# A change to a kernel

A Trainium2 kernel in raw Bass for eight cores. Each change is traced through the code before it is run; then its result is given, and at the end why.

## The inputs

From the reference program:

~~~python
D_MODEL = 1024
BATCH = 8
SEQ = 2048
DEPTH = 2
DEC_BATCH = 128
DEC_SEQ = 1
PAST_LEN = 16384
PAGE_SIZE = 128
N_MIXERS = 2
N_CONV_LAYERS = (DEPTH + 1) // 2
N_GMLP_LAYERS = DEPTH // 2
CONV_WIDTH = 31
CONV_CTX = CONV_WIDTH - 1
GMLP_CHUNK = 128
GMLP_WIDTH = 2 * D_MODEL
GMLP_GROUPS = 8
GMLP_GROUP_DIM = GMLP_WIDTH // GMLP_GROUPS
D_FF = -(-8 * D_MODEL // (3 * 256)) * 256
EPS = 1e-6
kernel_name = "hybrid_conformer_conv_chunk_gmlp_adaln_step"
def setup_inputs(seed: int = 0) -> dict:
    key = jax.random.key(seed)
    ks = iter(jax.random.split(key, 40))
    f32 = jnp.float32
    nrm = lambda shape, s: jax.random.normal(next(ks), shape, f32) * s
    gain = lambda shape: 1.0 + nrm(shape, 0.02)
    D, E, F, C, G = D_MODEL, GMLP_WIDTH, D_FF, GMLP_CHUNK, GMLP_GROUPS
    NA, NB = N_CONV_LAYERS, N_GMLP_LAYERS
    return {
        "x_prompt": nrm((BATCH, SEQ, D), 1.0),
        "x_sample": nrm((DEC_BATCH, DEC_SEQ, D), 1.0),
        "c_prompt": nrm((BATCH, D), 1.0),
        "c_sample": nrm((DEC_BATCH, D), 1.0),
        "state_conv": nrm((NA, DEC_BATCH, CONV_CTX, D), 0.5),
        "w_ada": nrm((DEPTH, D, 6 * D), 0.5 * D ** -0.5),
        "b_ada": nrm((DEPTH, 6 * D), 0.02),
        "norm_mix_g": gain((DEPTH, D)),
        "norm_ffn_g": gain((DEPTH, D)),
        "final_norm_g": gain((D,)),
        "conv_w_pw1": nrm((NA, D, 2 * D), D ** -0.5),
        "conv_b_pw1": nrm((NA, 2 * D), 0.02),
        "conv_w_dw": nrm((NA, CONV_WIDTH, D), CONV_WIDTH ** -0.5),
        "conv_b_dw": nrm((NA, D), 0.02),
        "conv_ln_g": gain((NA, D)),
        "conv_ln_b": nrm((NA, D), 0.02),
        "conv_w_pw2": nrm((NA, D, D), D ** -0.5),
        "conv_b_pw2": nrm((NA, D), 0.02),
        "gmlp_w_in": nrm((NB, D, 2 * E), D ** -0.5),
        "gmlp_b_in": nrm((NB, 2 * E), 0.02),
        "gmlp_ln_g": gain((NB, E)),
        "gmlp_ln_b": nrm((NB, E), 0.02),
        "gmlp_w_s": nrm((NB, G, C, C), C ** -0.5),
        "gmlp_b_s": gain((NB, G, C)),
        "gmlp_w_out": nrm((NB, E, D), E ** -0.5),
        "gmlp_b_out": nrm((NB, D), 0.02),
        "ffn_w_gate": nrm((DEPTH, D, F), D ** -0.5),
        "ffn_w_up": nrm((DEPTH, D, F), D ** -0.5),
        "ffn_w_down": nrm((DEPTH, F, D), F ** -0.5),
    }
~~~

## The kernel

This version passes the check below. Parts that the changes do not touch are left out, as marked.

~~~python
import contextlib
import numpy as np
import concourse.bass as bass
import concourse.mybir as mybir
from concourse.bass_utils import run_bass_kernel_spmd
F32 = mybir.dt.float32
BF16 = mybir.dt.bfloat16
I32 = mybir.dt.int32
AF = mybir.ActivationFunctionType
ALU = mybir.AluOpType
AX = mybir.AxisListType
NCORES = 8
D = 1024
KC = 8
SEQ = 2048
NT = 512
NTI = 4
NS = 16
E = 2048
EC = 16
FF = 2816
FCH = 22
CW = 31
CTX = 30
EPS = 1e-6
SLOT = 4096
NSLOT = 6
UNIT_CHUNKS = (4, 4, 4, 2, 4, 4)
NU = len(UNIT_CHUNKS)
PP_LAYOUT = [('nmg0', 8), ('nmg1', 8), ('nfg0', 8), ('nfg1', 8), ('fng', 8), ('bada0', 48), ('bada1', 48),
# ... lines 31 to 33 left out
PP_OFF = {}
# ... lines 35 to 38 left out
NPP = _o
NX = NS
SUBS = ((0, 0, 248, NX), (0, 248, 264, 0), (1, 0, NT, 0), (2, 0, NT, 0), (3, 0, NT, 0))
NSUB = len(SUBS)
LASTSUB = (1, 2, 3, 4)
def width(sub):
    return SUBS[sub][2] + SUBS[sub][3]
class Count:
    def __init__(self, known):
        self.sem = None
        self.n = 0
        self.known = known
        self.seen = {}
    def did(self, *key):
        self.n += 1
        self.seen[key] = self.n
        return self.sem, 1
    def landed(self, *key):
        self.n += 16
        self.seen[key] = self.n
        return self.sem, 16
    def mark(self, *key):
        self.seen[key] = self.n
    def at(self, *key):
        assert not self.known or key in self.known, key
        return self.sem, self.known.get(key, 1)
    def all(self):
        return self.sem, max(self.known.values(), default=1)
class Lane:
    def __init__(self, engine):
        self.engine = engine
        self.past = {}
    def wait_ge(self, sem, value):
        if self.past.get(sem.name, 0) < value:
            self.past[sem.name] = value
            self.engine.wait_ge(sem, value)
NORMS = {}
for _t in range(NTI):
    NORMS['c', _t] = dict(l=0, half=1, dst=8 * (_t % 2), rs=78.25, tm=(80.25, 82.25), chunks=False)
    NORMS['f', _t] = dict(l=0, half=2, dst=(16, 0, 8, 24.25)[_t], rs=(24.5, 74.5, 74.5, 74.5)[_t],
                          tm=((26.5, 30.5), (76.5, 80.5), (76.5, 82.5), (76.5, 82.5))[_t], chunks=False)
    NORMS['g', _t] = dict(l=1, half=1, dst=33.5 if _t % 2 == 0 else 0, rs=71.5, tm=(73.5,), chunks=True)
    NORMS['h', _t] = dict(l=1, half=2, dst=(8, 33.5, 16.25, 24.25)[_t], rs=71.5, tm=(73.5,), chunks=False)
def weight_plan():
    def unit(l, u):
        return [('g', l, u), ('u', l, u), ('d', l, u)]
# ... lines 85 to 102 left out
class Background:
    def __init__(self):
        self.q = []
    def add(self, tag, gen):
        self.q.append((tag, gen))
    def step(self, n=1):
        for _ in range(n):
            while self.q:
                if next(self.q[0][1], self) is self:
                    self.q.pop(0)
                    continue
                break
    def finish(self, tag):
        while any(t == tag for t, _ in self.q):
            for _ in self.q[0][1]:
                pass
            self.q.pop(0)
def stages():
    out = []
    emit = out.append
    bank_n = [0, 0]
    kept = set()
    bg = Background()
    def bank():
        while True:
            b = bank_n[0] % 8
            bank_n[0] += 1
            if b not in kept:
                return b
    plan = weight_plan()
    slots = [(k, None) for k in range(NSLOT)]
    where = {}
    def pump(n=99):
        while plan and slots and n:
            n -= 1
            k, old = slots.pop(0)
            key = plan.pop(0)
            where[key] = k
            emit(('load', key, k, old))
    def free(key):
        emit(('free', key))
        slots.append((where[key], key))
        pump()
    def steps(g, n):
        for _ in range(n):
            next(g, None)
    def norm(nid):
        lag = len(NORMS[nid]['tm'])
        for a in (0, 4):
            emit(('nsq', nid, a))
            yield
        yield
        if nid in (('g', 1), ('h', 1), ('h', 2), ('h', 3)):
            yield
            yield
        emit(('nsum', nid, bank()))
        yield
        emit(('nrs', nid))
        yield
        for c in range(KC):
            if c >= lag:
                emit(('nfin', nid, c - lag))
            emit(('nst', nid, c))
            yield
        for c in range(KC - lag, KC):
            emit(('nfin', nid, c))
    def final(t):
        for a in (0, 4):
            emit(('fsq', t, a))
            yield
        yield
        emit(('fsum', t, bank()))
        yield
        emit(('frs', t))
        yield
        for c in range(KC):
            emit(('fout', t, c))
            if c % 2 == 1:
                yield
    def sample_norm(nid):
        emit(('snsq', nid))
        yield
        yield
        emit(('sn', nid, bank()))
        yield
    def ada(l, j, h, b=None):
        emit(('ada', l, j, h, bank() if b is None else b))
        free(('ada', l, j, h))
        emit(('adat', l, j, h))
    def ffn_tile(l, u, sub, hid, place, tick):
        n = UNIT_CHUNKS[u]
        for hc in range(n):
            emit(('gu', l, u, sub, hc, bank(), bank(), hid, place))
            tick()
            if (l, u, sub, hc) == (1, NU - 1, NSUB - 1, 1):
                bg.step(1)
        if u == NU - 1 and sub == NSUB - 1:
            free(('g', l, u))
            free(('u', l, u))
            if l == 1:
                bg.finish(('fin', NTI - 2))
                emit(('lstart',))
                for h, m0 in ((0, 0), (0, 4), (1, 0)):
                    emit(('ldn', h, m0, [bank() for _ in range(4)], hid))
                emit(('lsum', 0, bank()))
                emit(('lrs', 0))
                emit(('ldn', 1, 4, [bank() for _ in range(4)], hid))
                emit(('lout', 0))
                emit(('lsum', 1, bank()))
# ... lines 212 to 214 left out
        for m0 in (0, 4):
            banks = [bank() for _ in range(4)]
            emit(('dn', l, u, sub, m0, banks, hid))
            for mi in range(4):
                emit(('dnx', l, u, sub, m0 + mi, banks[mi], hid))
                if mi % 2 == 1:
                    tick()
    def ffn_phase(l, before=None, halves=(), last=None, done=()):
        it = 0
        for u in range(NU):
            if before is not None:
                before(u)
            lastu = u == NU - 1
            for sub in range(NSUB):
                t = SUBS[sub][0]
                if u == 0 and sub not in done:
                    bg.finish(('f' if l == 0 else 'h', t))
                if lastu and sub > 1 and last is not None:
                    last(t - 1)
                if u > 0 or sub not in done:
                    ffn_tile(l, u, sub, it % 2, 1, lambda: bg.step(1 if sub < 2 else 2))
                it += 1
                if t in (1, 2) and 2 * u + t - 1 < len(halves):
                    ada(*halves[2 * u + t - 1])
            for k in ('d',) if lastu else ('g', 'u', 'd'):
                free((k, l, u))
        if last is not None and l == 0:
            last(NTI - 1)
    def z_tile(t):
        for j in range(KC):
            emit(('z', t, j, bank(), bank()))
            yield
    un = [0]
    def taps(p):
        emit(('u', p, un[0] % 4))
        un[0] += 1
# ... lines 251 to 269 left out
        def silu(c):
            emit(('silu', h, c))
            if c == 3:
                emit(('back', h, 0))
# ... lines 274 to 280 left out
    def finish_half(h):
        emit(('back', h, 1))
        emit(('again', h))
    def e_tile(t):
        for m in range(KC):
            emit(('e', t, m, bank()))
            yield
# ... lines 288 to 320 left out
    for _ in n0:
# ... lines 322 to 334 left out
    for j, (n, m) in enumerate(((2, 0), (1, 0), (2, 1), (2, 1), (2, 1), (2, 1), (2, 1), (1, 1))):
# ... lines 336 to 340 left out
        if j in (5, 7):
            ada(*halves.pop(0))
    bg.finish(('c', 2))
    steps(c0, 2)
    bg.add(('c', 3), norm(('c', 3)))
# ... lines 346 to 352 left out
    steps(sg, 9)
    bg.finish(('c', 3))
    for _ in c0:
        pass
# ... lines 357 to 366 left out
    for _ in ln0:
# ... lines 368 to 390 left out
    for _ in c1:
        pass
    for _ in f0:
# ... lines 394 to 399 left out
    def tick():
        steps(f1, 1)
        if ticks[0] in (3, 5, 7, 8, 9, 11, 12, 13, 14):
            steps(ln1, 1)
        ticks[0] += 1
    ffn_tile(0, 0, 0, 0, 0, tick)
    ffn_tile(0, 0, 1, 1, 0, tick)
    for _ in ln1:
        pass
    finish_half(1)
    emit(('cssc',))
    ffn_tile(0, 0, 2, 0, 0, lambda: None)
    f2, f3 = norm(('f', 2)), norm(('f', 3))
    e2 = e_tile(2)
    steps(e2, 5)
    steps(f2, 1)
    for _ in e2:
        pass
    steps(f2, 1)
    e3 = e_tile(3)
    for n in (0, 3, 3, 3, 3, 0, 0, 0):
        steps(e3, 1)
        steps(f2, n)
    bg.add(('f', 2), f2)
    steps(f3, 2)
    bg.add(('f', 3), f3)
    for h in range(2):
        free(('pw2', h))
    def before(u):
        if 1 <= u <= 3:
            emit(('gset', u - 1, bank(), bank()) if u == 3 else ('gset', u - 1))
    def last0(t):
        if t in (0, 1):
            bg.add(('g', t), norm(('g', t)))
    ffn_phase(0, before, [(1, j, h) for j in range(5) for h in (0, 1)], last0, (0, 1, 2))
    bg.finish(('g', 0))
    def bank4():
        g = bank_n[1] % 2
        bank_n[1] += 1
        return 4 * g
    def v_tile(t):
        for q in range(4):
            emit(('v', t, q, bank4()))
            if t == 1 and q in (1, 2):
                ada(1, 5, q - 1, (bank_n[1] % 2) * 4 + 3)
    sbank = 7
    def u_tile(t):
        n = [0]
        if t == 0:
            kept.add(sbank)
        for c in range(EC):
            first = [cc for cc in range(c, min(c + (4 if t == 0 and c == 0 else 2), c // 4 * 4 + 4))]
            if c % 4 == 0:
                ub = {}
            for cc in first:
                if cc not in ub:
                    ub[cc] = bank()
                    emit(('ug', t, cc, ub[cc]))
            if t == 0 and c == 0:
                emit(('sv', sbank))
            emit(('um', t, c, ub[c], bank(), n[0] % 2))
            n[0] += 1
            if t == 0 and c == 2:
                sb = bank(), bank()
                emit(('svp', *sb))
            if t == 0 and c == 5:
                emit(('svn', *sb))
            if t == 0 and c == 13:
                emit(('svm',))
# ... lines 469 to 476 left out
    def o_tile(t):
        ob = [bank(), bank()]
        if t == NTI - 1:
            for m in range(2):
                emit(('oa', t, m, ob[m]))
        for m in range(KC):
            emit(('o', t, m, ob[m] if m < 2 else bank()))
            if t == 0 and m % 2 == 1:
                emit(('so', m // 2, bank()))
            if m % 2 == 1:
                free(('wo', t, m // 2))
            bg.step(2 if t < NTI - 1 else 1)
    for _ in sample_norm('g'):
        pass
    v_tile(0)
    for t in range(NTI):
        if t == 3:
            bg.finish(('h', 0))
            bg.add(('h', 1), norm(('h', 1)))
        u_tile(t)
        if t + 1 < NTI:
            bg.finish(('g', t + 1))
            v_tile(t + 1)
            if t + 2 == NTI:
# ... lines 501 to 507 left out
        else:
            bg.finish(('h', 1))
            bg.add(('h', 2), norm(('h', 2)))
        o_tile(t)
    bg.add(('h', 3), norm(('h', 3)))
    def last1(t):
        if t == 1:
            emit(('sfsq',))
            emit(('sfin', bank()))
        bg.add(('fin', t), final(t))
    ffn_phase(1, last=last1)
    return out
def build_program():
    first = lay_program(None)[1]
    return lay_program(first)[0]
def lay_program(known):
    nc = bass.Bass("TRN2", target_bir_lowering=False)
    def din(name, shape):
        return nc.dram_tensor(name, list(shape), F32, kind="ExternalInput").ap()
    def dout(name, shape):
        return nc.dram_tensor(name, list(shape), F32, kind="ExternalOutput").ap()
    def scratch(name, shape):
        return nc.dram_tensor(name, list(shape), BF16, kind="Internal").ap()
    xp_d = din("xp", [NTI, 128, KC, NT])
    xs_d = din("xs", [128, KC, NS])
    cin_d = din("cin", [128, KC, 1 + NS])
# ... lines 534 to 557 left out
    ZD = [scratch("scr_z%d" % t, [128, 4, KC, 136]) for t in range(NTI)]
    BD = [scratch("scr_b%d" % k, [128, 4, 1024]) for k in range(4)]
    SCR = {(n, h): scratch("scr_%s%d" % (n, h), [128, 4096]) for n in ('wu', 'wo') for h in range(4)}
    def sb(name, shape, dt=F32):
        return nc.alloc_sbuf_tensor(name, list(shape), dt)
    X = sb("X", [128, KC, SEQ])
    XS = sb("XS", [128, KC, NS])[:, :, :]
    PP = sb("PP", [128, NPP])
    ONES = sb("ONESB", [128, 128], BF16)[:, :]
    CS = sb("CS", [128, KC, 1 + NS], BF16)[:, :, :]
    MOD = sb("MOD0", [128, 6, KC, 1 + NS])
    DER = sb("DER0", [128, 3, KC, 1 + NS])
    ZS = sb("ZS", [128, KC, NS])[:, :, :]
    VF = sb("VFs", [128, EC, NS])[:, :, :]
    ST2 = sb("ST2", [128, 3 * NS])
    HB1 = sb("HB1", [128, 8])
    ZL = sb("ZL", [128, KC, 32])
    WORK = (nc.sbuf_base + 31) // 32 * 32
    WEND = nc.sbuf_usable_end // 32 * 32
    TEMP = WEND - WORK - NSLOT * SLOT * 2
    PS = nc.alloc_psum_tensor("PS", [128, 8, 512], F32)
    made = {}
    def at(name, kb, shape, dt=F32):
        lo = int(kb * 1024)
        size = int(np.prod(shape[1:])) * (4 if dt == F32 else 2)
        assert lo % 32 == 0 and lo + size <= TEMP, (name, kb)
        if (name, lo) not in made:
            v = nc.alloc_sbuf_tensor_at("%s_%d" % (name, len(made)), list(shape), dt, offset=WORK + lo)
            made[name, lo] = v[tuple(slice(None) for _ in shape)]
        return made[name, lo]
    WNAME = {'ada': 'Wada', 'pw1': 'Wpw1', 'pw2': 'Wpw2', 'g': 'Wg', 'u': 'Wu', 'd': 'Wd', 'wv': 'Wv', 'wu': 'Wgu',
# ... lines 589 to 602 left out
    ORDER = stages()
    W = {}
    SLOT_OF = {}
    for st in ORDER:
# ... lines 607 to 612 left out
    def ppc(name, c):
        o, w = PP_OFF[name]
        return PP[:, o + c:o + c + 1]
    def ppv(name):
        o, w = PP_OFF[name]
        return PP[:, o:o + w]
    def xc(t, c):
        return X[:, c, t * NT:(t + 1) * NT]
    def x3(t, a=0, b=KC):
        return X[:, a:b, t * NT:(t + 1) * NT]
    def modcol(j, c):
        return MOD[:, j, c, 0:1]
    def mods(j):
        return MOD[:, j, :, 1:1 + NS]
    def dercol(j, c):
        return DER[:, j, c, 0:1]
    def ders(j):
        return DER[:, j, :, 1:1 + NS]
    o_w = PP_OFF['wdw'][0]
    WDW = PP[:, o_w:o_w + 248].rearrange("p (c k) -> p c k", c=KC)
    CIN = at("CIN", 62.5, [128, KC, 1 + NS])
    SG = at("SG", 16, [128, NT])
    ZT = at("ZT", 20, [128, 4, KC, 136], BF16)
    ZR = [at("ZR", kb, [128, 2, 4, KC, 136], BF16) for kb in (28.5, 45.5)]
    U = [at("U", 62.5 + 2.25 * i, [128, 9, 32, 4], BF16) for i in range(4)]
    YB = [at("YB", 71.5 + 2 * i, [128, NT], BF16) for i in range(2)]
    YQ = [at("YQ", 72.5 + 2 * i, [128, NT], BF16) for i in range(2)]
    WK = at("WK", 75.5, [128, 32, 9, 4], BF16)
    DE = at("DE", 77.75, [128, 32, 4], BF16)
    OQ = at("OQ", 78, [128, 128], BF16)
    CTXF = at("CTXF", 45.5, [128, KC, NS, CTX])
    SA = at("SA", 18, [128, 2 * KC, NS])
    YS = at("YS", 19, [128, KC, NS])
    HBS = at("HBS", 19.5, [128, KC, NS], BF16)
    BBS = at("BBS", 19.75, [128, KC, NS], BF16)
    BBR = [at("BBR", kb, [128, 4, KC, 256], BF16) for kb in (28.5, 45.5)]
    BBC = [[at("BBC", kb + 8 * k, [128, 4, 4, 256], BF16) for k in range(2)] for kb in (0, 28.5)]
    LN = [[at("LN", kb, [128, 256]) for kb in kbs] for kbs in ((78.25, 79.25, 80.25), (82.5, 83.5, 78.5))]
    TT = [at("TT", 78.5 + 2 * i, [128, NT]) for i in range(2)]
    TTS = at("TTS", 82.5, [128, KC, NS])
    HID = [[at("HID", kb, [128, 4, NT], BF16) for kb in kbs] for kbs in ((62.5, 66.5), (41.5, 45.5))]
    SGT = [[at("SGT", kb, [128, NT]) for kb in kbs] for kbs in ((70.5, 72.5), (49.5, 51.5))]
    SGS = [at("SGS", kb, [128, KC, NS]) for kb in (61.5, 32.5)]
    R = at("R", 57.5, [128, EC, 128])
    ROW = R[0:2, :, :].rearrange("p c t -> p (c t)")
    WT = at("WT", 65.5, [128, 8, 128], BF16)
    BVHL = at("BVHL", 67.5, [128, E], BF16)
    TRILB = at("TRILB", 75.5, [128, 128], BF16)
    VS = [at("V", kb, [128, E]) for kb in (8, 49.5)]
    VNB = at("VNB", 16.25, [128, 4, E], BF16)
    UMS = at("UMS", 32.5, [128, EC, NS], BF16)
    VBS = at("VBS", 84.25, [128, EC, NS], BF16)
    STT = [at("ST", 33.25 + 0.125 * i, [128, 32]) for i in range(2)]
    UM = at("UM", 41.5, [128, EC, NT], BF16)
    UF = [at("Uf", 75.5 + 2 * i, [128, NT]) for i in range(2)]
    MX = [at("MX", 79.5 + 2 * i, [128, NT]) for i in range(2)]
    FRS = at("fRS", 53.5, [128, NT])
    FSQ = at("fSQ", 57.5, [128, KC, NT], BF16)
    FRH = at("fRH", 53.5, [128, 2, NT // 2])
    FSH = at("fSH", 57.5, [128, 2, KC, NT // 2], BF16)
    def norm_out(nid):
        if nid in (('f', 0), ('h', 0)):
            return hf0(nid[0])[:, :, NX:NX + NT]
        return at("H" + nid[0], NORMS[nid]['dst'], [128, KC, NT], BF16)
    def hf0(half):
        return at("H" + half, NORMS[half, 0]['dst'], [128, KC, NX + NT], BF16)
    def norm_rs(nid):
        return at("RS" + nid[0], NORMS[nid]['rs'], [128, NT])
    def norm_tm(nid, c):
        tm = NORMS[nid]['tm']
        return at("TM" + nid[0], tm[c % len(tm)], [128, NT])
    SNORM = {'c': (HBS, ST2[:, 0:NS], SA[:, 0:KC, :], 0, 0),
             'f': (hf0('f')[:, :, 0:NS], ST2[:, 0:NS], at("T3S", 83, [128, KC, NS]), 2, 3),
             'g': (at("HS", 32.25, [128, KC, NS], BF16), norm_rs(('g', 0))[:, 0:NS],
                   norm_tm(('g', 0), 0)[:, 0:KC * NS].rearrange("p (c n) -> p c n", c=KC), 0, 0),
             'h': (hf0('h')[:, :, 0:NS], norm_rs(('g', 0))[:, 0:NS],
                   norm_tm(('g', 0), 0)[:, 0:KC * NS].rearrange("p (c n) -> p c n", c=KC), 2, 3)}
    HS = SNORM['g'][0]
    def vbuf(t, q):
        return VS[q % 2 if t == 0 else 0]
    def hf(l, sub):
        t, c0, n, ns = SUBS[sub]
        half = 'f' if l == 0 else 'h'
        if t:
            return norm_out((half, t))
        return hf0(half)[:, :, NX + c0 - ns:NX + c0 + n]
    names = ['pe_done', 'act_done', 'dve_done', 'pool_done']
    names += ['slot%d' % k for k in range(NSLOT)]
    names += ['cin', 'pp', 'xs', 'wk', 'de', 'oq', 'ctx', 'zs', 'csp', 'cssc', 'wst', 'tril', 'bv', 'row', 'bs', 'gv', 'ys']
    names += ['x%d' % i for i in range(5)]
    for i in range(8):
        names += ['zout%d' % i, 'zin%d' % i, 'xagain%d' % i, 'keep%d' % i]
    for i in range(4):
        names += ['bout%d' % i, 'bin%d' % i]
    names += ['y%d' % i for i in range(20)]
    C = {n: Count((known or {}).get(n, {})) for n in names}
    PE, ACT, DVE, POOL = C['pe_done'], C['act_done'], C['dve_done'], C['pool_done']
    SLOTS = [C['slot%d' % k] for k in range(NSLOT)]
    def weights(key):
        return SLOTS[SLOT_OF[key]].at(key)
    def x_there(nid, c):
        l, t = nid
        if l == 'c':
            return C['x%d' % (c // 4)].at() if t == 0 else C['x%d' % (t + 1)].at()
        if l == 'f':
            return DVE.at('e', t, c)
        if l == 'g':
            return DVE.at('dnx', 0, NU - 1, LASTSUB[t], c)
        return DVE.at('o', t, c)
    def tensor(pe):
        empty = {}
        def fill(b, who):
            for w in empty.get(b, ()):
                pe.wait_ge(*w)
            empty[b] = who
        def group(out, pairs, start=True, stop=True):
            n = len(pairs)
            for i, (a, m) in enumerate(pairs):
                ins = pe.engine.matmul(out, lhsT=a, rhs=m, start=(start and i == 0), stop=(stop and i == n - 1))
            return ins
        for st in ORDER:
            k = st[0]
            if k == 'free':
                PE.mark('free', st[1])
            elif k == 'ada':
                _, l, j, h, b = st
                key = ('ada', l, j, h)
                fill(b, [DVE.at('mod', l, j, h)])
                pe.wait_ge(*ACT.at('cs'))
                pe.wait_ge(*weights(key))
                for m in range(4):
                    ins = group(PS[:, b, m * (1 + NS):(m + 1) * (1 + NS)],
                                [(W[key][:, kc, m * 128:(m + 1) * 128], CS[:, kc, :]) for kc in range(KC)])
                ins.then_inc(*PE.did('ada', l, j, h))
            elif k == 'nsum':
                _, nid, b = st
                H = norm_out(nid)
                fill(b, [ACT.at('nln', nid)])
                pe.wait_ge(*DVE.at('ones'))
                pe.wait_ge(*ACT.at('nsq', nid, 4))
                group(PS[:, b, :], [(ONES, H[:, c, :]) for c in range(KC)]).then_inc(*PE.did('nsum', nid))
            elif k == 'sn':
                _, s, b = st
                fill(b, [ACT.at('snln', s)])
                pe.wait_ge(*ACT.at('snsq', s))
                group(PS[:, b, 0:NS], [(ONES, SNORM[s][0][:, c, :]) for c in range(KC)]).then_inc(*PE.did('sn', s))
            elif k == 'z':
                _, t, j, bg, bv = st
                H = norm_out(('c', t))
                w = W['pw1', j // 2]
                pe.wait_ge(*weights(('pw1', j // 2)))
                fill(bg, [ACT.at('z', t, j)])
                pe.wait_ge(*ACT.at('nfin', ('c', t), KC - 1))
                o = 256 + j % 2 * 128
                group(PS[:, bg, :], [(w[:, kc, o:o + 128], H[:, kc, :]) for kc in range(KC)]).then_inc(*PE.did('zg', t, j))
                o = j % 2 * 128
                fill(bv, [DVE.at('z', t, j)])
                group(PS[:, bv, :], [(w[:, kc, o:o + 128], H[:, kc, :]) for kc in range(KC)]).then_inc(*PE.did('z', t, j))
            elif k == 'dw':
                _, h, p, b = st
                c, bb = p // 2, p % 2
                fill(b, [ACT.at('dw', h, p)])
                pe.wait_ge(*DVE.at('u', h, 2 * p + 1))
                for t in (2 * h, 2 * h + 1):
                    pe.wait_ge(*C['zin%d' % (2 * t + c // 4)].at())
                for i in range(2):
                    u = U[(2 * p + i) % 4]
                    ins = group(PS[:, b, 256 * i:256 * i + 256],
                                [(u[:, d].rearrange("p i q -> p (i q)"), ZR[h][:, :, 2 * bb + i, c, 8 - d:136 - d])
                                 for d in range(9)])
                ins.then_inc(*PE.did('dw', h, p))
            elif k == 'st':
                _, h, p = st
# ... lines 786 to 804 left out
            elif k == 'sz':
                b = st[1]
                fill(b, [DVE.at('sz')])
                pe.wait_ge(*DVE.at('sn', 'c'))
                for m in range(2 * KC):
                    w, o = W['pw1', m % 8 // 2], m // 8 * 256 + m % 2 * 128
# ... lines 811 to 813 left out
            elif k in ('sln', 'svp'):
# ... lines 815 to 818 left out
                pe.wait_ge(*DVE.at(k, 'yb'))
                group(PS[:, b1, 0:NS], [(ONES, yb[:, c, :]) for c in range(n)])
                fill(b2, [DVE.at(k, 'sums')])
                pe.wait_ge(*ACT.at(k, 'yq'))
                group(PS[:, b2, 0:NS], [(ONES, yq[:, c, :]) for c in range(n)]).then_inc(*PE.did(k))
            elif k == 'se':
                b = st[1]
# ... lines 826 to 833 left out
            elif k == 'gu':
                _, l, u, sub, hc, b1, b2, hid, place = st
                H, n = hf(l, sub), width(sub)
                wg, wu = W['g', l, u], W['u', l, u]
# ... lines 838 to 840 left out
                fill(b1, [ACT.at('sg', l, u, sub, hc)])
                pe.wait_ge(*ACT.at('nfin', (half, SUBS[sub][0]), KC - 1))
                if SUBS[sub][3]:
                    pe.wait_ge(*DVE.at('sn', half))
                group(PS[:, b1, 0:n], [(wg[:, kc, cols], H[:, kc, :]) for kc in range(KC)]).then_inc(*PE.did('g', l, u, sub, hc))
                pe.wait_ge(*weights(('u', l, u)))
                fill(b2, [DVE.at('hid', l, u, sub, hc)])
                group(PS[:, b2, 0:n], [(wu[:, kc, cols], H[:, kc, :]) for kc in range(KC)]).then_inc(*PE.did('u', l, u, sub, hc))
            elif k == 'dn':
                _, l, u, sub, m0, banks, hid = st
                n, w = UNIT_CHUNKS[u], width(sub)
                wd, hd = W['d', l, u], HID[0 if (l, u) == (0, 0) and sub < 3 else 1][hid]
                pe.wait_ge(*weights(('d', l, u)))
                for mi in range(4):
                    m = m0 + mi
                    fill(banks[mi], [DVE.at('dnx', l, u, sub, m)])
                    pe.wait_ge(*DVE.at('hid', l, u, sub, n - 2))
                    group(PS[:, banks[mi], 0:w], [(wd[:, hc, m * 128:(m + 1) * 128], hd[:, hc, 0:w]) for hc in range(n - 1)],
                          stop=False)
            elif k == 'dnx':
                _, l, u, sub, m, b, hid = st
                n, w = UNIT_CHUNKS[u], width(sub)
                wd, hd = W['d', l, u], HID[0 if (l, u) == (0, 0) and sub < 3 else 1][hid]
                pe.wait_ge(*DVE.at('hid', l, u, sub, n - 1))
                group(PS[:, b, 0:w], [(wd[:, n - 1, m * 128:(m + 1) * 128], hd[:, n - 1, 0:w])],
                      start=False).then_inc(*PE.did('dnx', l, u, sub, m))
# ... lines 867 to 874 left out
            elif k == 'v':
                _, t, q, b0 = st
                H = norm_out(('g', t))
                pe.wait_ge(*ACT.at('nfin', ('g', t), KC - 1))
                pe.wait_ge(*DVE.at('bv'))
                if (t, q) == (0, 0):
# ... lines 881 to 898 left out
            elif k == 'sv':
                b = st[1]
                pe.wait_ge(*DVE.at('sn', 'g'))
                fill(b, [DVE.at('sv'), DVE.at('sum')])
                for c in range(EC):
# ... lines 904 to 906 left out
            elif k == 'ug':
                _, t, c, b = st
                H = norm_out(('g', t))
# ... lines 910 to 956 left out
            elif k == 'fsum':
                _, t, b = st
                fill(b, [ACT.at('fln', t)])
                pe.wait_ge(*ACT.at('fsq', t, 4))
                group(PS[:, b, :], [(ONES, FSQ[:, c, :]) for c in range(KC)]).then_inc(*PE.did('fsum', t))
            elif k == 'sfin':
                b = st[1]
                fill(b, [ACT.at('sfln')])
                pe.wait_ge(*ACT.at('sfsq'))
                group(PS[:, b, 0:NS], [(ONES, FSQ[:, c, 0:NS]) for c in range(KC)]).then_inc(*PE.did('sfin'))
            elif k == 'ldn':
                _, h, m0, banks, hid = st
# ... lines 969 to 971 left out
                for mi in range(4):
                    m = m0 + mi
                    fill(banks[mi], [DVE.at('ldn', h, m)])
                    pe.wait_ge(*DVE.at('hid', 1, NU - 1, NSUB - 1, n - 1))
                    group(PS[:, banks[mi], 0:256], [(W['d', 1, NU - 1][:, hc, m * 128:(m + 1) * 128], HID[1][hid][:, hc, cols])
                                                    for hc in range(n)]).then_inc(*PE.did('ldn', h, m))
            elif k == 'lsum':
                _, h, b = st
                fill(b, [ACT.at('lln', h)])
                pe.wait_ge(*ACT.at('lsq', h, 4))
                group(PS[:, b, 0:256], [(ONES, FSH[:, h, c, :]) for c in range(KC)]).then_inc(*PE.did('lsum', h))
    def scalar(act):
        a = act.engine
        def root(rs, ps, key, scale):
            a.activation(out=rs, in_=ps, func=AF.Ln, bias=EPS, scale=scale).then_inc(*ACT.did(*key))
            act.wait_ge(*ACT.at(*key))
            return a.activation(out=rs, in_=rs, func=AF.Exp, scale=-0.5)
        for st in ORDER:
# ... lines 990 to 993 left out
            elif k == 'nsq':
# ... lines 995 to 1010 left out
                H = norm_out(nid)
                a.activation(out=H[:, c:c + 4, :], in_=x3(nid[1], c, c + 4), func=AF.Square).then_inc(*ACT.did('nsq', nid, c))
            elif k == 'nrs':
                nid = st[1]
                act.wait_ge(*PE.at('nsum', nid))
                if nid[1] > 0 and nid[0] != 'f':
                    act.wait_ge(*DVE.at('nst', (nid[0], nid[1] - 1), KC - 1))
                elif nid[0] == 'g':
                    act.wait_ge(*DVE.at('hid', 0, 0, 2, 3))
                elif nid[0] == 'h':
                    act.wait_ge(*DVE.at('sn', 'h'))
                elif nid == ('f', 1):
                    act.wait_ge(*PE.at('st', 1, 15))
# ... lines 1024 to 1026 left out
            elif k == 'nfin':
# ... lines 1028 to 1035 left out
                a.activation(out=ho, in_=hi, func=AF.Identity,
                             bias=modcol(0 if n['half'] == 1 else 3, c)).then_inc(*ACT.did('nfin', nid, c))
            elif k == 'snsq':
                s = st[1]
# ... lines 1040 to 1054 left out
            elif k == 'sn':
                _, s, b = st
                act.wait_ge(*PE.at('sn', s))
                if s == 'f':
                    act.wait_ge(*DVE.at('sln'))
# ... lines 1060 to 1083 left out
            elif k == 'ln':
                h = st[1]
                mean, rs, msq = LN[h]
                act.wait_ge(*DVE.at('lnv', h))
                a.activation(out=rs, in_=msq, func=AF.Ln, bias=EPS, scale=1.0).then_inc(*ACT.did('lnln', h))
                act.wait_ge(*ACT.at('lnln', h))
                a.activation(out=rs, in_=rs, func=AF.Exp, scale=-0.5).then_inc(*ACT.did('ln', h))
            elif k == 'silu':
                _, h, c = st
# ... lines 1093 to 1099 left out
            elif k == 'e':
# ... lines 1101 to 1106 left out
                else:
                    act.wait_ge(*DVE.at('lnc', 1, KC - 1))
                    act.wait_ge(*ACT.at('nfin', ('f', 1), KC - 1))
                act.wait_ge(*DVE.at('der', 0, 1))
                a.activation(out=TT[m % 2], in_=PS[:, b, :], func=AF.Identity, bias=dercol(1, m),
# ... lines 1112 to 1120 left out
            elif k == 'sln':
                act.wait_ge(*DVE.at('sln', 'sums'))
                root(ST2[:, NS:2 * NS], ST2[:, 2 * NS:3 * NS], ('sln', 'ln'), 1.0).then_inc(*ACT.did('sln', 'rs'))
                act.wait_ge(*DVE.at('sln'))
                act.wait_ge(*PE.at('sln'))
                a.activation(out=BBS, in_=YS, func=AF.Silu).then_inc(*ACT.did('sln', 'silu'))
            elif k == 'gu':
# ... lines 1128 to 1130 left out
                if hc > 1:
                    act.wait_ge(*DVE.at('hid', l, u, sub, hc - 2))
                elif (l, u, sub) == (0, 0, 0):
                    act.wait_ge(*PE.at('st', 1, 15))
# ... lines 1135 to 1139 left out
                else:
                    pu, ps = (u, sub - 1) if sub else (u - 1, NSUB - 1)
                    act.wait_ge(*DVE.at('hid', l, pu, ps, UNIT_CHUNKS[pu] - 2 + hc))
                a.activation(out=SGT[place][hc % 2][:, 0:n], in_=PS[:, b1, 0:n], func=AF.Silu).then_inc(*ACT.did('sg', l, u, sub, hc))
            elif k == 'v':
                _, t, q, b0 = st
                for hf_ in range(2):
# ... lines 1147 to 1151 left out
                    elif q:
                        act.wait_ge(*DVE.at('hid', 0, NU - 1, NSUB - 1, UNIT_CHUNKS[-1] - 1))
                    else:
                        act.wait_ge(*PE.at('u', 0, NU - 1, 3, UNIT_CHUNKS[-1] - 1))
# ... lines 1156 to 1164 left out
            elif k == 'svn':
                act.wait_ge(*DVE.at('svn', 'sums'))
                root(ST2[:, 2 * NS:3 * NS], ST2[:, NS:2 * NS], ('svn', 'ln'), 1.0).then_inc(*ACT.did('svn', 'rs'))
            elif k == 'um':
                _, t, c, b1, b, i = st
# ... lines 1170 to 1217 left out
    def vector(dve):
        v = dve.engine
        def tt(out, in0, in1, op):
            return v.tensor_tensor(out=out, in0=in0, in1=in1, op=op)
        def ts(out, in0, s1, op0, s2=None, op1=None):
            if s2 is None:
                return v.tensor_scalar(out=out, in0=in0, scalar1=s1, scalar2=None, op0=op0)
            return v.tensor_scalar(out=out, in0=in0, scalar1=s1, scalar2=s2, op0=op0, op1=op1)
        def stt(out, in0, s, in1, op0, op1):
            return v.scalar_tensor_tensor(out=out, in0=in0, scalar=s, in1=in1, op0=op0, op1=op1)
        def step(ins, *key):
            ins.then_inc(*DVE.did(*key))
            dve.wait_ge(*DVE.at(*key))
        def wide(ap, n):
            return ap.unsqueeze(2).broadcast_to([128, n, NS])
        def deep(ap, n):
            return ap.unsqueeze(1).broadcast_to([128, n, NS])
        for st in ORDER:
            k = st[0]
            if k == 'start':
                v.memset(ONES, 1.0).then_inc(*DVE.did('ones'))
                o_b = PP_OFF['b1'][0]
                dve.wait_ge(*C['pp'].at())
# ... lines 1241 to 1258 left out
            elif k == 'nst':
# ... lines 1260 to 1266 left out
                if c >= lag:
                    dve.wait_ge(*ACT.at('nfin', nid, c - lag))
                stt(norm_tm(nid, c), xc(nid[1], c), dercol(dj, c), norm_rs(nid), ALU.mult, ALU.mult).then_inc(*DVE.did('nst', nid, c))
            elif k == 'sn':
                s = st[1]
# ... lines 1272 to 1274 left out
                if s == 'f':
                    dve.wait_ge(*ACT.at('nfin', ('c', 3), KC - 1))
                dve.wait_ge(*DVE.at('der', l, dj))
                dve.wait_ge(*DVE.at('mod', l, jsh, 1))
                step(tt(t3, XS, deep(rs, KC), ALU.mult), 'sn1', s)
                step(tt(t3, t3, ders(dj), ALU.mult), 'sn2', s)
                tt(H, t3, mods(jsh), ALU.add).then_inc(*DVE.did('sn', s))
            elif k == 'z':
                _, t, j, bg, bv = st
# ... lines 1284 to 1316 left out
            elif k == 'ln':
                h = st[1]
                mean, rs, msq = LN[h]
                dve.wait_ge(*PE.at('st', h, 15))
                dve.wait_ge(*ACT.at('nfin', ('c', 3), KC - 1))
                if h:
                    dve.wait_ge(*DVE.at('e', 1, KC - 1))
# ... lines 1324 to 1328 left out
                step(tt(rs, mean, mean, ALU.mult), 'ln4', h)
                tt(msq, msq, rs, ALU.subtract).then_inc(*DVE.did('lnv', h))
            elif k == 'lnc':
                _, h, c = st
                mean, rs, msq = LN[h]
                y = X[:, c, h * 1024:(h + 1) * 1024].rearrange("p (b s) -> p b s", b=4)
                if h:
                    dve.wait_ge(*POOL.at('lnm', h, c))
                else:
                    dve.wait_ge(*ACT.at('yq', h, 2 * c + 1))
                    step(tt(y, y, mean.unsqueeze(1).broadcast_to([128, 4, 256]), ALU.subtract), 'lnm', h, c)
                dve.wait_ge(*ACT.at('ln', h))
                tt(y, y, rs.unsqueeze(1).broadcast_to([128, 4, 256]), ALU.mult).then_inc(*DVE.did('lnc', h, c))
            elif k == 'e':
                _, t, m, b = st
# ... lines 1344 to 1346 left out
            elif k == 'sred':
                dve.wait_ge(*POOL.at('staps'))
                v.tensor_reduce(out=YS, in_=CTXF, axis=AX.X, op=ALU.add).then_inc(*DVE.did('sred'))
            elif k == 'sz':
                b = st[1]
                dve.wait_ge(*PE.at('sz'))
                dve.wait_ge(*DVE.at('sn', 'c'))
                tt(SA, PS[:, b, 0:2 * KC * NS].rearrange("p (m n) -> p m n", n=NS), wide(ppv('b1'), 2 * KC),
                   ALU.add).then_inc(*DVE.did('sz'))
# ... lines 1356 to 1364 left out
            elif k in ('sln', 'svp', 'svn'):
# ... lines 1366 to 1372 left out
                if sums:
                    dve.wait_ge(*PE.at(k))
                    step(ts(mean, PS[:, b1, 0:NS], 1.0 / dim, ALU.mult), k, 1)
                    step(tt(msq, mean, mean, ALU.mult), k, 2)
                    stt(msq, PS[:, b2, 0:NS], 1.0 / dim, msq, ALU.mult, ALU.subtract).then_inc(*DVE.did(k, 'sums'))
                if k == 'svn' and sums:
                    continue
                dve.wait_ge(*ACT.at(k, 'rs'))
                step(tt(y, y, deep(mean, n), ALU.subtract), k, 3)
                step(tt(y, y, deep(rs, n), ALU.mult), k, 4)
# ... lines 1383 to 1388 left out
            elif k == 'se':
                b = st[1]
                dve.wait_ge(*PE.at('se'))
                dve.wait_ge(*ACT.at('nfin', ('c', 3), KC - 1))
                dve.wait_ge(*DVE.at('der', 0, 1))
                step(tt(TTS, PS[:, b, 0:KC * NS].rearrange("p (c n) -> p c n", c=KC), mods(2), ALU.mult), 'se', 'read')
                step(tt(TTS, TTS, ders(1), ALU.add), 'se', 1)
                tt(XS, XS, TTS, ALU.add).then_inc(*DVE.did('se'))
            elif k == 'gu':
# ... lines 1398 to 1401 left out
                if hc == 0:
                    if hid_user[l, u, sub] is not None:
                        dve.wait_ge(*PE.at(*hid_user[l, u, sub]))
                    elif (l, u, sub) == (0, 0, 3):
                        dve.wait_ge(*C['bout2'].at())
                        dve.wait_ge(*C['bout3'].at())
                tt(HID[place][hid][:, hc, 0:n], SGT[place][hc % 2][:, 0:n], PS[:, b2, 0:n], ALU.mult).then_inc(*DVE.did('hid', l, u, sub, hc))
            elif k == 'dnx':
                _, l, u, sub, m, b, hid = st
# ... lines 1411 to 1414 left out
                if u == 0:
                    dve.wait_ge(*ACT.at('nsq', ('f' if l == 0 else 'h', t), 4))
                x, gs = xc(t, m)[:, c0:c0 + n], SGS[0 if (l, u) == (0, 0) else 1]
                ins = stt(x, PS[:, b, ns:ns + n], modcol(5, m), x, ALU.mult, ALU.add)
# ... lines 1419 to 1529 left out
            elif k == 'ldn':
                _, h, m0, banks, hid = st
                for mi in range(4):
                    m = m0 + mi
# ... lines 1534 to 1544 left out
    def gpsimd(pool):
        g = pool.engine
        going = []
        def turn():
            if len(going) >= 3:
                pool.wait_ge(*going[-3])
        def begun(c, *key):
            going.append(c.at(*key))
        for st in ORDER:
# ... lines 1554 to 1562 left out
            elif k == 'load':
                _, key, slot, old = st
                src, a, b = piece(key)
                if key[0] in ('wu', 'wo') and key[1] > 0:
                    src = SCR[key[0], key[2]]
                    pool.wait_ge(*C['keep%d' % ((0 if key[0] == 'wu' else 4) + key[2])].at())
                if old is not None:
                    pool.wait_ge(*PE.at('free', old))
                    if old[0] in ('wu', 'wo') and old[1] == 0:
                        pool.wait_ge(*C['keep%d' % ((0 if old[0] == 'wu' else 4) + old[2])].at())
                if key == ('g', 0, 0):
                    pool.wait_ge(*C['bin0'].at())
                    pool.wait_ge(*C['bin1'].at())
                turn()
                g.dma_start(out=W[key].rearrange("p a b -> p (a b)"), in_=src).then_inc(*SLOTS[slot].landed(key))
                begun(SLOTS[slot], key)
            elif k == 'taploads':
                for n, out, src in (('wk', WK, wk_d[:, :, :, :]), ('de', DE, de_d[:, :, :]), ('oq', OQ, oq_d[:, :])):
                    turn()
                    g.dma_start(out=out, in_=src).then_inc(*C[n].landed())
                    begun(C[n])
            elif k == 'staps':
                pool.wait_ge(*C['ctx'].at())
                pool.wait_ge(*C['pp'].at())
                g.tensor_tensor(out=CTXF, in0=CTXF, in1=WDW[:, :, 0:CTX].unsqueeze(2).broadcast_to([128, KC, NS, CTX]),
                                op=ALU.mult).then_inc(*POOL.did('staps'))
            elif k == 'ln' and st[1]:
                h = st[1]
                mean = LN[h][0]
                pool.wait_ge(*DVE.at('lnv', h))
                for c in range(KC):
                    y = X[:, c, h * 1024:(h + 1) * 1024].rearrange("p (b s) -> p b s", b=4)
                    pool.wait_ge(*ACT.at('yq', h, 2 * c + 1))
                    g.tensor_tensor(out=y, in0=y, in1=mean.unsqueeze(1).broadcast_to([128, 4, 256]),
                                    op=ALU.subtract).then_inc(*POOL.did('lnm', h, c))
            elif k == 'gset' and st[1] == 0:
                pool.wait_ge(*PE.at('dnx', 0, 0, 2, KC - 1))
                turn()
                g.dma_start(out=WT, in_=wsT_d[:, :, :]).then_inc(*C['wst'].landed())
                begun(C['wst'])
                pool.wait_ge(*ACT.at('nfin', ('f', 3), KC - 1))
                turn()
                g.dma_start(out=TRILB, in_=tril_d[:, :]).then_inc(*C['tril'].landed())
                begun(C['tril'])
                pool.wait_ge(*DVE.at('bv0'))
                turn()
                g.dma_start(out=BVHL[0:2, :], in_=rw_d[0:2, 0:E]).then_inc(*C['bv'].landed())
                begun(C['bv'])
    def sync(sp):
        s = sp.engine
        for st in ORDER:
            k = st[0]
            if k == 'start':
                s.dma_start(out=CIN, in_=cin_d[:, :, :]).then_inc(*C['cin'].landed())
                s.dma_start(out=PP[:, :], in_=pp_d[:, :]).then_inc(*C['pp'].landed())
                s.dma_start(out=XS, in_=xs_d[:, :, :]).then_inc(*C['xs'].landed())
            elif k == 'ctx':
                sp.wait_ge(*weights(('pw1', 2)))
                s.dma_start(out=CTXF, in_=scT_d[:, :, :, :]).then_inc(*C['ctx'].landed())
            elif k == 'z' and st[2] % 4 == 3:
                _, t, j, bg, bv = st
                h, tb, half = t // 2, t % 2, j // 4
                i = 2 * t + half
                cs = slice(4 * half, 4 * half + 4)
                sp.wait_ge(*DVE.at('z', t, j))
                if t == 0:
                    sp.wait_ge(*DVE.at('halo0'))
                s.dma_start(out=ZD[t][:, :, cs, :].rearrange("p q c s -> p q (c s)"),
                            in_=ZT[:, :, cs, :].rearrange("p q c s -> p q (c s)")).then_inc(*C['zout%d' % i].landed())
# ... lines 1632 to 1640 left out
            elif k == 'back':
# ... lines 1642 to 1650 left out
                else:
                    sp.wait_ge(*C['bout0'].at())
                    sp.wait_ge(*C['bout1'].at())
                    sp.wait_ge(*ACT.at('nfin', ('f', 0), KC - 1))
                s.dma_start(out=BBC[h][half].rearrange("p q c s -> p q (c s)"), in_=BD[i]).then_inc(*C['bin%d' % i].landed())
            elif k == 'again':
# ... lines 1657 to 1707 left out
    for st in ORDER:
# ... lines 1709 to 1726 left out
    with contextlib.ExitStack() as es:
        for n in names:
            C[n].sem = es.enter_context(nc.semaphore(n))
        block = es.enter_context(nc.Block())
        @block.tensor
        def _(e):
            tensor(Lane(e))
        @block.scalar
        def _(e):
            scalar(Lane(e))
        @block.vector
        def _(e):
            vector(Lane(e))
        @block.gpsimd
        def _(e):
            gpsimd(Lane(e))
        @block.sync
        def _(e):
            sync(Lane(e))
    return nc, {n: C[n].seen for n in names}
_NC_CACHE = {}
PERM = np.arange(128).reshape(32, 4).T.reshape(-1)
ORDER = (np.arange(NTI)[:, None] * NT + np.arange(NT).reshape(128, 4).T.reshape(1, -1)).reshape(-1)
def _cols(v):
    v = np.asarray(v, dtype=np.float32).reshape(-1, 128)
    return np.ascontiguousarray(v.T)
def kernel(x_prompt, x_sample, c_prompt, c_sample, state_conv, w_ada, b_ada, norm_mix_g, norm_ffn_g,
# ... lines 1754 to 1791 left out
    oq = np.ascontiguousarray(np.tile(np.eye(4, dtype=np.float32), (32, 32)))
# ... lines 1793 to 1824 left out
    R = res.results
# ... lines 1826 to 1838 left out
~~~

## The check

Each version is built for the chip and then run in the instruction-level simulator with its race detector on. The run must end, and the outputs must be finite and agree with the reference within bounds. A version can fail by a data race, a semaphore race, a deadlock, NaN or inf, wrong values, a read of memory that it has not written, or a refusal by the build. The simulator fills memory that was never written with NaN and refuses most reads of bytes that still belong to an earlier tile. The race detector takes semaphore waits and drains, with what follows from them, as order. Queue order serves between TensorE's matmuls and transposes, except in the row-tile case below; on another engine it does not order a compute instruction's write after an earlier compute instruction's read, whatever the distance. It also counts as data races, when nothing orders them, two engines on one PSUM bank and 32-partition quadrant, reads included; two matmuls from different row tiles of one tiling mode into one bank and quadrant; and two Pool instructions in which different Q7 cores both read or both write the same 16 partitions, the cores being counted from each operand's start partition. A wait on an engine's compute instruction covers its earlier compute instructions. Most reads of SBUF or PSUM bytes last written under another tensor's name are refused, padding included.

## Change 1, to the kernel above

~~~diff
--- before.py
+++ after.py
@@ -151,10 +151,11 @@
         for a in (0, 4):
             emit(('nsq', nid, a))
             yield
-        yield
-        if nid in (('g', 1), ('h', 1), ('h', 2), ('h', 3)):
-            yield
-            yield
+        if nid[0] in 'gh':
+            for i in range(5):
+                emit(('npre', nid, i))
+                yield
+        yield
         emit(('nsum', nid, bank()))
         yield
         emit(('nrs', nid))
@@ -432,7 +433,7 @@
         if t in (0, 1):
             bg.add(('g', t), norm(('g', t)))
     ffn_phase(0, before, [(1, j, h) for j in range(5) for h in (0, 1)], last0, (0, 1, 2))
-    bg.finish(('g', 0))
+    bg.finish(('g', 1))
     def bank4():
         g = bank_n[1] % 2
         bank_n[1] += 1
@@ -678,6 +679,8 @@
         return at("H" + half, NORMS[half, 0]['dst'], [128, KC, NX + NT], BF16)
     def norm_rs(nid):
         return at("RS" + nid[0], NORMS[nid]['rs'], [128, NT])
+    def norm_pair(nid):
+        return at("PR" + nid[0], NORMS[nid]['rs'], [128, 2, NT], BF16)
     def norm_tm(nid, c):
         tm = NORMS[nid]['tm']
         return at("TM" + nid[0], tm[c % len(tm)], [128, NT])
@@ -749,6 +752,10 @@
                 H = norm_out(nid)
                 fill(b, [ACT.at('nln', nid)])
                 pe.wait_ge(*DVE.at('ones'))
+                if nid[0] in 'gh':
+                    pe.wait_ge(*POOL.at('npre', nid, 4))
+                    group(PS[:, b, :], [(ONES, norm_pair(nid)[:, i, :]) for i in range(2)]).then_inc(*PE.did('nsum', nid))
+                    continue
                 pe.wait_ge(*ACT.at('nsq', nid, 4))
                 group(PS[:, b, :], [(ONES, H[:, c, :]) for c in range(KC)]).then_inc(*PE.did('nsum', nid))
             elif k == 'sn':
@@ -1595,6 +1602,32 @@
                     pool.wait_ge(*ACT.at('yq', h, 2 * c + 1))
                     g.tensor_tensor(out=y, in0=y, in1=mean.unsqueeze(1).broadcast_to([128, 4, 256]),
                                     op=ALU.subtract).then_inc(*POOL.did('lnm', h, c))
+            elif k == 'npre':
+                _, nid, i = st
+                H, total, pair = norm_out(nid), norm_tm(nid, 0), norm_pair(nid)
+                def plus(out, in0, in1, *key, op=ALU.add):
+                    g.tensor_tensor(out=out, in0=in0, in1=in1, op=op).then_inc(*POOL.did('npre', nid, *key))
+                    pool.wait_ge(*POOL.at('npre', nid, *key))
+                if i == 0:
+                    pool.wait_ge(*ACT.at('nsq', nid, 4))
+                    if nid[1] > 0:
+                        pool.wait_ge(*ACT.at('nfin', (nid[0], nid[1] - 1), KC - 1))
+                    elif nid[0] == 'g':
+                        pool.wait_ge(*DVE.at('hid', 0, 0, 2, 3))
+                        pool.wait_ge(*ACT.at('nfin', ('f', 3), KC - 1))
+                    else:
+                        pool.wait_ge(*DVE.at('sn', 'h'))
+                        pool.wait_ge(*ACT.at('nfin', ('g', 3), KC - 1))
+                    plus(total, H[:, 0, :], H[:, 1, :], 's', 1)
+                    plus(total, total, H[:, 2, :], 's', 2)
+                elif i < 4:
+                    for c in ((3, 4), (5, 6), (7,))[i - 1]:
+                        plus(total, total, H[:, c, :], 's', c)
+                    if i == 3:
+                        g.tensor_copy(out=pair[:, 0, :], in_=total).then_inc(*POOL.did('npre', nid, 'high'))
+                        pool.wait_ge(*POOL.at('npre', nid, 'high'))
+                else:
+                    plus(pair[:, 1, :], total, pair[:, 0, :], 4, op=ALU.subtract)
             elif k == 'gset' and st[1] == 0:
                 pool.wait_ge(*PE.at('dnx', 0, 0, 2, KC - 1))
                 turn()
~~~

### Trace

1. The diff, hunk by hunk.
 - `norm`: for 'g' and 'h' norms five `('npre', nid, i)` steps follow the two `nsq`. The special extra yields for g1, h1, h2 and h3 go, and one plain yield stays before `nsum`.
 - `bg.finish(('g', 0))` becomes `bg.finish(('g', 1))`, ahead of `sample_norm('g')` and `v_tile(0)`.
 - `norm_pair`: new names "PRg"/"PRh", [128, 2, 512] BF16 at `rs` = 71.5.
 - PE `nsum` for g/h: two matmuls over the pair after `POOL.at('npre', nid, 4)`, instead of eight over `H`.
 - Pool `npre`: running sum in `norm_tm(nid, 0)` (73.5), a copy to `pair[:, 0]`, a remainder to `pair[:, 1]`, all on `pool_done`.

2. Shapes and legality. The pair is 2*512*2 = 2048 bytes, 71.5 to 73.5, exactly the bytes of RSg/RSh (512*4). The total is TM, 73.5 to 75.5. No space is added. All Pool operands are SBUF; the Trainium skill's PSUM page forbids only PSUM to this engine. bf16 inputs with an fp32 output, and an fp32 to bf16 copy, start element-aligned. The matmul reads bf16 ONES and a bf16 [128, 512] slice into one bank. Closed.

3. Loop by hand for g0. i=0: total = H0 + H1 (key 's',1), then += H2 ('s',2). i=1: H3, H4. i=2: H5, H6. i=3: H7, then the copy 'high'. i=4: `pair[:, 1] = total - pair[:, 0]`, key ('npre', nid, 4). That is 7 + 1 + 1 = 9 increments. All eight chunks are added once. `did` records each key and `at` finds the same key in the second layout. Every `plus` waits for its own count, and 'high' is waited for before i=4, so each read-after-write on Pool has a semaphore wait. All operands start at partition 0, so each Q7 core keeps its own 16 partitions. Nothing here is unordered.

4. Values. `H` holds the same bf16 squares as before. The total is fp32, and a bf16 head plus a bf16 remainder keep about 16 bits of it. ONES times both rows sums over partitions in fp32 with start on the first and stop on the second. The mean square is therefore close to the earlier one. No wrong scale appears.

5. Names and first writes. Does anything read bytes last written under another name? `total` is written from H0 and H1 before it is read. Both pair rows are written under PR before PE reads them. ACT then writes RS through `root` before reading it, and `nst` writes TM before `nfin` reads it. `H` is read under `norm_out(nid)`, the name `nsq` writes. Closed.

6. Order within one norm. Can `nfin` overwrite H while Pool reads it? ACT `nrs` waits `PE.at('nsum', nid)`, PE waits npre 4, and npre 4 follows every H read that Pool waited for. The same chain puts the RS write after the pair reads. DVE's `nst` writes TM and needs RS; its RS wait is probably in lines left out, as it was needed before. Given it, TM is overwritten only after npre 4.

7. Order between norms. For t > 0 Pool waits `ACT.at('nfin', (nid[0], nid[1] - 1), KC - 1)`. nfin 7 consumes nst 7, the last reader of RS, so both RS and TM of the previous norm are free. For g0: SGT place 0 covers 70.5 to 74.5, and its last reader is `DVE.at('hid', 0, 0, 2, 3)` (unit 0 has four chunks; sub 2 is the last in place 0). RSf at 74.5 to 76.5 overlaps TM at 74.5 to 75.5; `ACT.at('nfin', ('f', 3), KC - 1)` follows f3's last `nst`. YB and YQ lie below SGT in time, since ACT's first place-0 `gu` waits `PE.at('st', 1, 15)`. BVHL ends at 71.5 and TRILB begins at 75.5. Closed.

8. The sample norm shares RSg and TMg. With g1 finished first, can ACT `sn` 'g' overwrite RSg under g1's `nst`? ACT has already executed nfin g1 c=7, which needed nst g1 7, so no. DVE's t3 into TMg reads the rs that ACT produces after nfin g1 7; a wait on that instruction covers the earlier ones.

9. Can g2's Pool write hit sample 'g' scratch? The only explicit guards are nsq g2 and nfin g1, and neither names `sn`. g2's H is at 33.5, the buffer of g0, read by PE in v_tile(0) and `ug` of tile 0. `nsq` g2 must follow those reads. `sv` on PE waits `DVE.at('sn', 'g')` and is emitted at c=0, ahead of `ug` for c=4 onward. A wait on a late `ug` thus covers `sn`. The exact wait in `nsq` is left out, but that overwrite has to be ordered for g2 to be right.

10. h0: Pool waits `DVE.at('sn', 'h')` and nfin g3, covering sample 'h' scratch and the last g norm. h1 to h3 follow step 7. Could the `sn` wait deadlock? ACT's `nrs` h0 already waits it, so `sn` 'h' precedes `nrs` in ORDER. Whether it precedes npre 0 rests on the lines near the end of the tile loop, which are left out. `Background` runs its queue serially, so a sample norm run before the add precedes it.

11. Pool also issues weight loads, so can npre block them fatally? npre waits on nsq, nfin and hid emitted earlier in ORDER. The weights those depend on were loaded at an earlier `free`. PE's `nsum` wait likewise names an earlier npre. With every wait pointing backward, no cycle forms; loads are only delayed.

12. Banks. g0 gains five steps and g1 three, so nsum's `bank()` shifts. `fill` waits on each bank's recorded reader. In u_tile(0) banks 0 to 3 of a local count are ahead, with two `svp` banks soon after and bank 7 kept: would an nsum there wrap onto an unread `ug` bank? g1 is now complete before it, and g2 cannot start while g0's H is in use, so that tight stretch has none. Elsewhere `ug` runs about two ahead. The h norms now have more yields before nsum than before, and `bg.finish` completes any rest. No wrap onto an unread bank is found.

13. Weighing. No fault follows from the printed lines. The riskiest new access is Pool's early write of TM and the pair into bytes shared with RS, SGT and sample scratch; it is closed by the `hid`/`nfin` waits for g0, nfin of the previous norm, `sn` for h0, and for g2 by `sv` behind `DVE.at('sn', 'g')`. The left-out `nsq` waits and the placement of `sample_norm('h')` are the remaining doubt. The forecast is a pass.

Verdict before the run: it passes the check (chance of passing: 82 in 100).

### Result

The version passed the check. It also gave the right result on a Trainium2 chip.

## Why change 1 passed

A near version deadlocked:

~~~text
DeadlockException: Deadlock detected!
simulate(): machine quiescent with 5 timeline(s) still parked — deadlock:
  Core 0: DVE waits for PE, PE waits for PL, PL waits for DVE.
  Core 0: DVE is stuck at I-15139 (EventSemaphore, just before kernel.py:1234): pe_done (Sem100) is 638 and must be >= 640. PE I-5778 (Matmult, kernel.py:734) would add 1, but comes 2 instructions after I-5776, where PE is stuck; 738 more instructions would add to it.
[cut]
~~~

From that version to this one:

~~~diff
--- before.py
+++ after.py
@@ -434,5 +434,5 @@
             bg.add(('g', t), norm(('g', t)))
     ffn_phase(0, before, [(1, j, h) for j in range(5) for h in (0, 1)], last0, (0, 1, 2))
-    bg.finish(('g', 0))
+    bg.finish(('g', 1))
     def bank4():
         g = bank_n[1] % 2
@@ -1619,6 +1619,4 @@
                         pool.wait_ge(*DVE.at('sn', 'h'))
                         pool.wait_ge(*ACT.at('nfin', ('g', 3), KC - 1))
-                    if nid == ('g', 1):
-                        pool.wait_ge(*DVE.at('sn', 'g'))
                     plus(total, H[:, 0, :], H[:, 1, :], 's', 1)
                     plus(total, total, H[:, 2, :], 's', 2)
~~~

The easiest place to break is the scratch at 71.5 and 73.5: the pair and total of `g` norms share bytes with sample norm `'g'`, through `norm_rs(('g', 0))` and `norm_tm(('g', 0), 0)`. Someone must go first. The stage order puts `npre` of `('g', 1)` first: g0 joins the queue before sub 2 of the last unit, three tiles give 3 × 16 = 48 background steps, and each `g` norm yields 18 times. On that count g1 is emitted whole inside `ffn_phase`, and `sample_norm('g')` comes after it. ACT then reaches `sn` only after g1's last `nfin`.

The near version made Pool execute `pool.wait_ge(*DVE.at('sn', 'g'))` for `('g', 1)`, which waits forward. The message fits: PE is stuck at I-5776, and I-5778, the Matmult that would increment, is two later, the shape of the two-matmul `nsum` group. Likely PE waits for `npre` of g1, Pool for `sn`, and DVE, with `pe_done` 638 against 640, for PE work past I-5778, before it can reach `sn`.

Removing that wait is what removes the cycle. By the count above, `bg.finish(('g', 1))` emits nothing further here and states the order; that line alone was not run. The deciding rule comes from code and message: engines run their streams in order, so a wait must not name a later stage that depends on the waiting one.

The trace in hindsight. The forecast was right. Step 8 decided it: with g1 before the sample norm, ACT "has already executed nfin g1 c=7", so the shared scratch is free. Step 11 gave the matching condition, "every wait pointing backward", which the near version breaks. Checked again: 9 Pool increments per norm, SGT place 0 at 70.5 to 74.5, five extra yields for g0 and three for g1. Steps 9 and 10 rested on left-out lines, the waits of `nsq` and the placing of sample norm `'h'`; step 6 took DVE's wait for RS as probable. The pass settles these doubts for the simulator, and the run on the chip gave the right result.

To carry over. When work is moved to another engine and reuses scratch shared with a second user, find which user the stage order emits first by counting the background steps, and check that no new wait names a stage emitted later.
